# A change to a kernel

A Trainium2 kernel in raw Bass. Each change is traced through the code before it is run; then its result is given, and at the end why.

## The inputs

From the reference program:

~~~python
D_MODEL = 1024
BATCH = 1
SEQ = 256
DEPTH = 2
HEAD_DIM = 64
N_HEADS_A = 4
N_HEADS_B = 4
N_HEADS_C = 4
N_HEADS_D = 4
WA = N_HEADS_A * HEAD_DIM
WB = N_HEADS_B * HEAD_DIM
WC = N_HEADS_C * HEAD_DIM
WD = N_HEADS_D * HEAD_DIM
MIX_WIDTH = WA + WB + WC + WD
DIFF_HALF = HEAD_DIM // 2
Q_BLOCK = 128
MOBA_BLOCK = 256
MOBA_TOPK = 3
DSA_Q_RANK = 128
DSA_KV_RANK = 128
IDX_HEADS = 4
IDX_DIM = 64
DSA_TOPK_MAX = 256
T5_BUCKETS = 32
T5_MAX_DIST = 128
N_BIAS_HEADS = N_HEADS_A + N_HEADS_B + N_HEADS_D
D_FF = 2816
CONV_WIDTH = 3
EPS = 1e-6
NEG = -1e30
SPLIT_SIZES = (WA, WA, WA,
               WB, WB, WB,
               WC, WC, WC, N_HEADS_C, WC,
               DSA_Q_RANK, DSA_KV_RANK, IDX_DIM, IDX_HEADS)
IN_COLS = sum(SPLIT_SIZES)
kernel_name = "hybrid_parallel_heads_diff_moba_fox_dsa_convffn"
_drawn_inputs = setup_inputs
def setup_inputs(seed: int = 0) -> dict:
    key = jax.random.key(seed)
    ks = jax.random.split(key, 20)
    f32 = jnp.float32
    def nrm(k, shape, scale):
        return jax.random.normal(k, shape, f32) * scale
    return {
        "x": nrm(ks[0], (BATCH, SEQ, D_MODEL), 1.0),
        "c": nrm(ks[1], (BATCH, D_MODEL), 1.0),
        "w_ada": nrm(ks[2], (DEPTH, D_MODEL, 6 * D_MODEL), D_MODEL ** -0.5),
        "b_ada": nrm(ks[3], (DEPTH, 6 * D_MODEL), 0.02),
        "norm1_gain": 1.0 + nrm(ks[4], (DEPTH, D_MODEL), 0.02),
        "w_in": nrm(ks[5], (DEPTH, D_MODEL, IN_COLS), D_MODEL ** -0.5),
        "f_bias": 2.0 + nrm(ks[6], (DEPTH, N_HEADS_C), 0.5),
        "diff_lambda": nrm(ks[7], (DEPTH, 4, DIFF_HALF), 0.1),
        "diff_subln_gain": 1.0 + nrm(ks[8], (DEPTH, HEAD_DIM), 0.02),
        "w_dq_up": nrm(ks[9], (DEPTH, DSA_Q_RANK, WD), DSA_Q_RANK ** -0.5),
        "w_didx_q": nrm(ks[10], (DEPTH, DSA_Q_RANK, IDX_HEADS * IDX_DIM), DSA_Q_RANK ** -0.5),
        "w_dkv_up": nrm(ks[11], (DEPTH, DSA_KV_RANK, 2 * WD), DSA_KV_RANK ** -0.5),
        "w_out": nrm(ks[12], (DEPTH, MIX_WIDTH, D_MODEL), MIX_WIDTH ** -0.5),
        "t5_table": nrm(ks[13], (T5_BUCKETS, N_BIAS_HEADS), 0.5),
        "norm2_gain": 1.0 + nrm(ks[14], (DEPTH, D_MODEL), 0.02),
        "w_ffn_up": nrm(ks[15], (DEPTH, D_MODEL, 2 * D_FF), D_MODEL ** -0.5),
        "ffn_conv_w": nrm(ks[16], (DEPTH, CONV_WIDTH, 2 * D_FF), CONV_WIDTH ** -0.5),
        "ffn_conv_b": nrm(ks[17], (DEPTH, 2 * D_FF), 0.02),
        "w_ffn_down": nrm(ks[18], (DEPTH, D_FF, D_MODEL), D_FF ** -0.5),
        "final_gain": 1.0 + nrm(ks[19], (D_MODEL,), 0.02),
    }
def setup_inputs(seed=0):
    import zlib
    import numpy as np
    out = dict(_drawn_inputs(seed))
    spreads = {}
    factors = {'norm1_gain': 4.199,
     'diff_lambda': 3.941,
     'diff_subln_gain': 7.942,
     'norm2_gain': 2.919,
     'ffn_conv_b': 3.515,
     'final_gain': 2.887}
    for name, (base, spread) in spreads.items():
        noise = np.random.default_rng([zlib.crc32(name.encode()), seed]).standard_normal(out[name].shape)
        drawn = base * np.exp(spread * noise) if base else spread * noise
        out[name] = __import__('jax').numpy.asarray(drawn.astype(out[name].dtype))
    for name, factor in factors.items():
        out[name] = (out[name] * factor).astype(out[name].dtype)
    return out
~~~

## The kernel

This version passes the check below. Parts that the changes do not touch are left out, as marked.

~~~python
import math
from contextlib import ExitStack
import concourse.bass as bass
import numpy as np
from concourse import mybir
F32 = mybir.dt.float32
F32R = mybir.dt.float32r
ACT = mybir.ActivationFunctionType
ALU = mybir.AluOpType
AX = mybir.AxisListType
P = 128
EPS = 1e-6
BIG = 1e30
TAKEN = -3e38
D_MODEL, SEQ, DEPTH, D_FF = 1024, 256, 2, 2816
HEAD, HALF, HEADS = 64, 32, 4
GROUP = HEADS * HEAD
KT = D_MODEL // P
TT = SEQ // P
UC = 256
FT = D_FF // P
STEPS = FT // 2
BUCKETS, T5_MAX = 32, 128
TOPK = min(256, SEQ // 4)
C_FC = 9 * GROUP
IN_COLS = C_FC + HEADS + GROUP + 2 * P + HEAD + HEADS
TAIL = IN_COLS - C_FC
T_GC, T_LAT = HEADS, HEADS + GROUP
T_KIDX = T_LAT + 2 * P
T_WIDX = T_KIDX + HEAD
IN_UNITS = [("tail", 512, TAIL - 512), ("tail", 256, 256), ("tail", 0, 256)]
NARROW = TAIL - 512
IN_UNITS += [(what, g, UC) for g in range(3) for what in "qkv"]
NI = len(IN_UNITS)
NO = D_MODEL // UC
PER_LAYER = NI + NO + 3 * STEPS
RAW = 3
MAPS = [(0, h, c) for h in range(4) for c in range(2)] + [(g, h, 0) for g in (1, 2, 3) for h in range(4)]
NM = len(MAPS)
SCALE = [HALF ** -0.5, HEAD ** -0.5, HEAD ** -0.5, HEAD ** -0.5]
# ... lines 41 to 43 left out
VROWS = [64 + 2 * FT, 4 * FT, 2 * FT + KT]
def bucket_rows():
    y = np.arange(384)
    dist = SEQ - 1 - y
    exact = BUCKETS // 2
    d = np.maximum(dist, 0)
    ratio = np.maximum(d, 1).astype(np.float32) / np.float32(exact)
    large = exact + (np.log(ratio) / np.float32(math.log(T5_MAX / exact)) * np.float32(BUCKETS - exact)).astype(np.int32)
    bucket = np.where(d < exact, d, np.minimum(large, BUCKETS - 1))
    rows = np.zeros((BUCKETS + 1, 384), np.float32)
    rows[bucket, y] = dist >= 0
    rows[BUCKETS] = dist < 0
    return rows
NA = 6 * D_MODEL // UC
SETUP_ADA = NA // 3
def mlp_pair(l, j):
    return [("pair", l + 1, 2)] if l + 1 < DEPTH and j == 0 else []
def mlp_ada(l, j):
    first = 4 + 2 * j
    return [("ada", l + 1, u) for u in range(first, first + 2)] if l + 1 < DEPTH and first < NA else []
# ... lines 64 to 78 left out
def layer_schedule(l):
# ... lines 80 to 85 left out
    at = [0]
    def next_sum():
        if len(summed) == 2 or not late:
            s.extend(("column",) + e[1:] for e in summed[:1 if late else 2])
            del summed[:1 if late else 2]
        if late:
            summed.append(late.pop(0))
            s.append(summed[-1])
    def values(ms):
        for m in ms:
            s.append(("values", m))
            if m % 4 == 3:
                s.append(("heads", m // 4))
            if m == 7:
                s.append(("subln", 0))
            if m == 9:
                s.append(("subln_end", 0))
    def maps(n):
        nonlocal scored, turned
        for m in scored:
            s.append(("probs", m))
        values(turned)
        turned = scored
        scored = list(range(at[0], min(at[0] + n, NM)))
        at[0] += len(scored)
        if scored:
            s.append(("scores", scored[0]))
        for m in scored:
            s.append(("softmax", m))
    for k in range(KT):
        s += [("unit", 0, k, k + 1), ("unit", 1, k, k + 1)]
    s += [("evac", 0), ("evac", 1), ("narrow", 0)]
    s += pairs[0:1]
    s += [("flip", 0)] if l == 0 else []
    s += [("split_hi", 3), ("latents_norm", 0), ("split_lo", 3), ("unit", 2, 0, 4)]
    s += [("pair_turn",) + e[1:] for e in pairs[0:1]]
    s += pairs[1:2]
    s += [("unit", 2, 4, KT), ("evac", 2), ("latents", 0)]
    s += [("pair_turn",) + e[1:] for e in pairs[1:2]]
    next_sum()
    s += [("split_hi", 4), ("split_lo", 4)]
    s += [("split_hi", 5), ("split_lo", 5), ("forget", 0)]
    for i in range(3, NI):
        s += [("unit", i, 0, KT), ("evac", i)]
        if i == 3:
            s.append(("latents_up", 0))
        if i == 4:
            s += [("forget_up", 0), ("index", 0), ("index", 1)]
        if i == 5:
            s += [("index", 2), ("index", 3)]
        s.append(("split_hi", i + RAW))
        if i >= 5:
            maps(2)
        next_sum()
        if i != NI - 1:
            s.append(("split_lo", i + RAW))
        if i >= 5:
            s += choose[:2 if i in (6, 7) else 1]
            choose = choose[2 if i in (6, 7) else 1:]
    s.append(("turn", 0))
    maps(2)
    s.append(("split_lo", NI + 2))
    s.append(("unit", NI, 0, 2))
    next_sum()
    s.append(("turn", 1))
    maps(2)
    s += [("unit", NI, 2, 4), ("unit", NI + 1, 0, 4)]
    next_sum()
    maps(2)
    s += [("turn", 2), ("unit", NI + 2, 0, 4)]
    next_sum()
    maps(0)
    s += [("unit", NI, 4, 6)]
    maps(0)
    s += [("unit", NI + 1, 4, 6), ("turn", 3), ("unit", NI + 2, 4, 6)]
    next_sum()
    assert not late and not summed
    if l + 1 < DEPTH:
        s.append(("pair", l + 1, 0))
    for i in range(NI, NI + NO):
        s.append(("unit", i, 6 if i < NI + 3 else 0, KT))
        if i == NI and l + 1 < DEPTH:
            s.append(("pair_turn", l + 1, 0))
        if i + RAW < NI + NO + 2:
            s.append(("split_hi", i + RAW))
        s.append(("resid", i - NI))
        if i > NI:
            s.append(("mean", i - NI - 1))
        if i + RAW < NI + NO + 2:
            s.append(("split_lo", i + RAW))
    s.append(("mean", NO - 1))
    return s
def trunk(nc, x, c, w_ada, b_ada, norm1_gain, w_in, f_bias, diff_lambda, diff_subln_gain, w_dq_up,
          w_didx_q, w_dkv_up, w_out, t5_table, norm2_gain, w_ffn_up, ffn_conv_w, ffn_conv_b,
          w_ffn_down, final_gain, buckets, out):
    DIRECT = direct_units()
    DSLOTS = 3
    direct_at = {u: a for a, u in enumerate(DIRECT)}
    schedules = [layer_schedule(l) for l in range(DEPTH)]
    lam_init = [0.8 - 0.6 * math.exp(-0.3 * l) for l in range(DEPTH)]
    with ExitStack() as ctx:
        def sb(name, shape, dt=F32):
            return ctx.enter_context(nc.sbuf_tensor(name, shape, dt))
        def sem(name):
            return ctx.enter_context(nc.semaphore(name))
        bank = [ctx.enter_context(nc.psum_tensor(f"bank{i}", [P, 512], F32)) for i in range(8)]
# ... lines 192 to 194 left out
        direct = [sb(f"direct{i}", [P, KT * UC]) for i in range(DSLOTS)]
# ... lines 196 to 212 left out
        cond = sb("cond", [P, KT, 32])
# ... lines 214 to 242 left out
        toeplitz = nc.dram_tensor("toeplitz", (3 * HEADS, 384), F32, kind="Internal").ap()
# ... lines 244 to 260 left out
        FLIP_BANKS = [2, 3, 4, 5, 6, 2]
# ... lines 262 to 266 left out
        raw_in = [sem(f"raw_in{i}") for i in range(RAW)]
        direct_in = [sem(f"direct_in{i}") for i in range(DSLOTS)]
        small_in = sem("small_in")
        x_in = sem("x_in")
# ... lines 271 to 274 left out
        bias_in = sem("bias_in")
        flip_ready = sem("flip_ready")
        flip_read = sem("flip_read")
        c_in = sem("c_in")
        c_turned = sem("c_turned")
        table_in = sem("table_in")
        diag_up = sem("diag_up")
        vec_turned = sem("vec_turned")
        x_turned = sem("x_turned")
        cond_ready = sem("cond_ready")
        lam_sem = sem("lam_sem")
        tab_ready = sem("tab_ready")
        lam_exp = sem("lam_exp")
        vec_in = sem("vec_in")
        tap_ready = sem("tap_ready")
        out_part = [sem(f"out_part{t}") for t in range(TT)]
        hi_done = sem("hi_done")
        lo_done = sem("lo_done")
        unit_used = sem("unit_used")
        direct_used = sem("direct_used")
        ada_summed = sem("ada_summed")
        ada_added = sem("ada_added")
        mod_ready = sem("mod_ready")
        mod_done = sem("mod_done")
        ada_rows = sem("ada_rows")
        ada_turned = sem("ada_turned")
        x_new = sem("x_new")
        squares = sem("squares")
        ms_ready = sem("ms_ready")
        ms_inv = sem("ms_inv")
        rooted = sem("rooted")
        diagonal_ready = sem("diagonal_ready")
        rstd_ready = sem("rstd_ready")
        scaled = sem("scaled")
        act_hi_ready = sem("act_hi_ready")
        act_lo_ready = sem("act_lo_ready")
        in_read = sem("in_read")
        narrow_turned = sem("narrow_turned")
        narrow_read = sem("narrow_read")
        lat_root = sem("lat_root")
        lat_ready = sem("lat_ready")
        latT_ready = sem("latT_ready")
        latT_read = sem("latT_read")
# ... lines 318 to 358 left out
        def unit_no(l, i):
            return PER_LAYER * l + i
        def vector_rows(l, t):
            return 2 * FT if (l, t) == (1, 2) else VROWS[t]
        def wait_raw(eng, n):
            eng.wait_ge(raw_in[n % RAW], 16 * (n // RAW + 1))
        def wait_used(eng, a):
            if DIRECT[a][1:] in sum_no and DIRECT[a][0] == "ada":
                eng.wait_ge(ada_summed, sum_no[DIRECT[a][1:]] + 1)
            else:
                eng.wait_ge(direct_used, product_no[DIRECT[a]] + 1)
        def direct_value(a):
            return 16 * sum(3 if DIRECT[b][0] == "dsa" else 1 for b in range(a % DSLOTS, a + 1, DSLOTS))
        def unit_bank(i):
            return bank[i % 2 if i < NI else i - NI]
        def ada_no(l, u):
            return NA * l + u
        def unit_width(i):
            return IN_UNITS[i][2] if i < NI else UC
        def unit_shape(i):
            return KT * unit_width(i)
        pair_no, sum_no = {}, {}
        for u in range(0, SETUP_ADA, 2):
            pair_no[(0, u)] = len(pair_no)
        for l in range(DEPTH):
            for e in schedules[l] + [e for j in range(STEPS) for e in mlp_pair(l, j) + mlp_ada(l, j)]:
                if e[0] == "pair":
                    pair_no[e[1:]] = len(pair_no)
                elif e[0] == "ada":
                    sum_no[e[1:]] = len(sum_no)
        product_no = {}
        for e in DIRECT:
            if e[0] == "dsa" or e[1:] not in sum_no:
                product_no[e] = len(product_no)
        SC = HEADS + NM
        turn_order = []
        for st, i in [e[:2] for e in schedules[0]]:
            if st == "probs":
                turn_order.append(("probs", i))
            elif st == "turn":
                turn_order += [("turn", i, 0)]
        NT = len(turn_order)
        turn_no = {k: n for n, k in enumerate(turn_order)}
        act_frees, dve_frees, freed_by = 0, 0, []
        for n, k in enumerate(turn_order):
            if k[0] == "turn":
                freed_by.append(("lo", k[1]))
            elif n % 2 == 0:
                act_frees += 1
                freed_by.append(("act", act_frees))
            else:
                dve_frees += 1
                freed_by.append(("dve", dve_frees))
        def wait_turned(eng, l, n, slack=0):
            kind, k = freed_by[n]
            if kind == "act":
                eng.wait_ge(pt_act, act_frees * l + k)
            elif kind == "dve":
                eng.wait_ge(pt_dve, dve_frees * l + k)
            else:
                eng.wait_ge(turn_lo, 4 * l + k + 1)
        block = ctx.enter_context(nc.Block())
        @block.sync
        def _(sp):
            def rows(t, first, src, n):
                sp.dma_start(rows_in[first:first + n, :, t, :], src.rearrange("l (r n) -> r l n", n=P)).then_inc(
                    rows_sem[min(t, 1)], 16)
            def load_direct(a):
                kind, l, u = DIRECT[a]
                if a >= DSLOTS:
                    wait_used(sp, a - DSLOTS)
                slot = direct[a % DSLOTS]
                if kind == "ada":
                    sp.dma_start(slot[:, :].rearrange("p (k n) -> p k n", k=KT),
                                 w_ada[l].rearrange("(k p) n -> p k n", p=P)[:, :, u * UC:(u + 1) * UC]).then_inc(
                        direct_in[a % DSLOTS], 16)
                else:
                    sp.dma_start(slot[:, 0:256], w_dq_up[l]).then_inc(direct_in[a % DSLOTS], 16)
                    sp.dma_start(slot[:, 256:512], w_didx_q[l]).then_inc(direct_in[a % DSLOTS], 16)
                    sp.dma_start(slot[:, 512:1024], w_dkv_up[l]).then_inc(direct_in[a % DSLOTS], 16)
            def load_unit(l, i):
                n = unit_no(l, i)
# ... lines 441 to 452 left out
            def load_mlp(l, o, what, j):
                n = unit_no(l, NI + NO + o)
                sp.wait_ge(lo_done, n - RAW + 1)
                dst = raw[n % RAW]
                if what == "down":
                    src = w_ffn_down[l, j * UC:(j + 1) * UC, :].rearrange("(f p) n -> p f n", p=P)
                    dst = dst[:, :].rearrange("p (f n) -> p f n", f=2)
                else:
                    c0 = j * UC + (D_FF if what == "value" else 0)
                    src = w_ffn_up[l].rearrange("(k p) n -> p k n", p=P)[:, :, c0:c0 + UC]
                    dst = dst[:, :].rearrange("p (k n) -> p k n", k=KT)
                sp.dma_start(dst, src).then_inc(raw_in[n % RAW], 16)
# ... lines 465 to 528 left out
            sp.wait_ge(stored, 16 * TT)
        @block.gpsimd
        def _(pool):
            nc.gpsimd.memset(ident[:, :], 0.0)
            nc.gpsimd.memset(reverse[:, :], 0.0)
            nc.gpsimd.memset(upto[:, :], 1.0)
            nc.gpsimd.memset(mean_w[:, :], 1.0 / D_MODEL)
            nc.gpsimd.memset(one[:, :], 1.0)
            nc.gpsimd.memset(minus_half[:, :], -0.5)
            nc.gpsimd.memset(ones[:, :], 1.0)
            nc.gpsimd.memset(half[:, :], 0.5).then_inc(consts, 1)
            pool.wait_ge(consts, 1)
            nc.gpsimd.affine_select(out=ident[:, :], in_=ident[:, :], compare_op=ALU.not_equal, fill=1.0, base=0,
                                    pattern=[[-1, P]], channel_multiplier=1)
            nc.gpsimd.affine_select(out=upto[:, :], in_=upto[:, :], compare_op=ALU.is_ge, fill=0.0, base=0,
                                    pattern=[[1, SEQ]], channel_multiplier=-1).then_inc(consts, 1)
            nc.gpsimd.affine_select(out=reverse[:, :], in_=reverse[:, :], compare_op=ALU.not_equal, fill=1.0,
                                    base=1 - P, pattern=[[1, P]], channel_multiplier=1).then_inc(consts, 1)
            def ada_sum(l, u):
                a, n = direct_at[("ada", l, u)], sum_no[(l, u)]
                w = direct[a % DSLOTS]
                pool.wait_ge(direct_in[a % DSLOTS], direct_value(a))
                nc.gpsimd.tensor_tensor(w[:, :].rearrange("p (k n) -> p k n", k=KT),
                                        w[:, :].rearrange("p (k n) -> p k n", k=KT),
                                        cond[:, :, 0:1].to_broadcast([P, KT, UC]), ALU.mult).then_inc(ada_added, 1)
                for step in range(1, 3):
                    pool.wait_ge(ada_added, 3 * n + step)
                    m = KT * UC >> step
                    nc.gpsimd.tensor_tensor(w[:, 0:m], w[:, 0:m], w[:, m:2 * m], ALU.add).then_inc(ada_added, 1)
                pool.wait_ge(ada_added, 3 * n + 3)
                pool.wait_ge(ada_turned, ada_no(l, u) - 1)
                half = slice((u % 2) * UC, (u % 2 + 1) * UC)
                nc.gpsimd.tensor_tensor(ada_row[:, half], w[:, 0:UC], w[:, UC:2 * UC], ALU.add).then_inc(ada_summed, 1)
            def inverse_root(n):
                pool.wait_ge(ms_inv, n + 1)
                nc.gpsimd.tensor_tensor(root[:, :], root[:, :], minus_half[:, :], ALU.pow).then_inc(rooted, 1)
            inverse_root(0)
            for l in range(DEPTH):
                if l:
                    inverse_root(2 * l)
                for e in schedules[l]:
                    if e[0] == "ada":
                        ada_sum(e[1], e[2])
                    elif e[0] == "latents_norm":
                        pool.wait_ge(lat_inv, l + 1)
                        nc.gpsimd.tensor_tensor(lat_ss[:, :], lat_ss[:, :], half[:, 0:4], ALU.pow).then_inc(lat_root, 1)
                    elif e[0] == "subln":
                        pool.wait_ge(sub_ss, l + 1)
                        nc.gpsimd.tensor_tensor(nrm[:, :], nrm[:, :], half[:, :], ALU.pow).then_inc(sub_root, 1)
                    elif e[0] == "forget":
                        pool.wait_ge(lf_ready, l + 1)
                        nc.gpsimd.tensor_copy(lf_wide, fz[:, 3, :].unsqueeze(2).to_broadcast([P, TT * HEADS, P])).then_inc(
                            lfw_ready, 1)
                    elif e[0] == "choose" and e[1] == 0:
                        pool.wait_ge(idx_acc, 2 * HEADS * (l + 1))
                        nc.gpsimd.affine_select(out=score[:, 0::2, :], in_=score[:, 0::2, :], compare_op=ALU.is_ge,
                                                fill=-BIG, base=0, pattern=[[0, 2], [-1, P]],
                                                channel_multiplier=1).then_inc(score_masked, 1)
                    elif e[0] == "forget_up":
                        for h in range(HEADS):
                            pool.wait_ge(ck_ready, HEADS * l + h + 1)
                            nc.gpsimd.affine_select(out=own_bias[:, h, 0::2, :], in_=own_bias[:, h, 0::2, :],
                                                    compare_op=ALU.is_ge, fill=BIG, base=0,
                                                    pattern=[[0, 2], [-1, P]], channel_multiplier=1).then_inc(
                                own_ready, 1)
                    elif e[0] == "softmax" and MAPS[e[1]][0] == 2:
                        h = MAPS[e[1]][1]
                        pool.wait_ge(chosen, l + 1)
                        if l == 0 and h == 0:
                            pool.wait_ge(flip_read, 6)
                        pool.wait_ge(low_ready, 2 * (NM * l + e[1]) + 2)
                        nc.gpsimd.tensor_tensor(own_bias[:, h, 0, :], score[:, 0, :], bias[:, 2 * HEADS + h, P:2 * P],
                                                ALU.add)
# ... lines 602 to 610 left out
        def _(pe):
            def product3(dst, lhs, rhs, first, last, check=False):
                (lh, ll), (rh, rl) = lhs, rhs
                pe.matmul(dst, lh, rh, start=first, stop=False, skip_group_check=check)
                pe.matmul(dst, lh, rl, start=False, stop=False, skip_group_check=check)
                return pe.matmul(dst, ll, rh, start=False, stop=last, skip_group_check=check)
            def ada(l, u):
                if (l, u) != (0, 0):
                    pe.wait_ge(mod_ready, ada_no(l, u))
                for half in range(2):
                    a = direct_at[("ada", l, u + half)]
                    pe.wait_ge(direct_in[a % DSLOTS], direct_value(a))
                    w = direct[a % DSLOTS][:, :].rearrange("p (k n) -> p k n", k=KT)
                    for i in range(2):
# ... lines 625 to 629 left out
            def ada_turn(l, u):
                pe.wait_ge(ada_rows, pair_no[(l, u)] + 1)
                for ct in range(4):
                    mm = pe.transpose(bank[7][:, ct * P:(ct + 1) * P], ada_row[:, ct * P:(ct + 1) * P], ident[:, :])
                mm.then_inc(ada_turned, 2)
            def ada_columns(l, u, n):
                pe.wait_ge(mod_ready, ada_no(l, u))
                pe.wait_ge(ada_summed, sum_no[(l, u)] + n)
                for ct in range(2 * n):
                    c0 = (u % 2) * UC + ct * P
                    mm = pe.matmul(bank[7][:, ct:ct + 1], ada_row[:, c0:c0 + P], ones[:, 0:1], start=True, stop=True)
                mm.then_inc(ada_turned, n)
                turned[0] = ada_no(l, u + n)
            turned = [SETUP_ADA]
            def mean_of(n, p):
                pe.wait_ge(squares, 4 * n + p + 1)
                if n and p == 0:
                    pe.wait_ge(mod_ready, turned[0])
                for k in (2 * p, 2 * p + 1):
                    for t in range(TT):
                        mm = pe.matmul(bank[7][:, t:t + 1], wide[:, k, t * P:(t + 1) * P], mean_w[:, :],
                                       start=(k == 0 and t == 0), stop=(k == KT - 1), skip_group_check=True)
                if p == KT // 2 - 1:
                    mm.then_inc(ms_ready, 1)
            def spread(n):
                for t in range(TT):
                    pe.wait_ge(diagonal_ready, TT * n + t + 1)
                    mm = pe.matmul(rstd[:, t * P:(t + 1) * P], ones[:, :], diagonal[:, t, :], start=True, stop=True,
                                   skip_group_check=True)
                mm.then_inc(rstd_ready, 1)
            def mean_square(n):
                for p in range(KT // 2):
                    mean_of(n, p)
                spread(n)
            def unit_product(l, i, bk, wait_act=None, k0=0, k1=KT):
# ... lines 665 to 669 left out
                if width < P:
                    for k in range(k0, k1):
                        if wait_act is not None:
                            pe.wait_ge(act_lo_ready, wait_act + k + 1)
                        mm = product3(bk[0:width, 0:SEQ], (wh[:, k, :], wl[:, k, :]), (act_hi[:, k, :], act_lo[:, k, :]),
# ... lines 675 to 677 left out
                for k in range(k0, k1):
                    for t in range(2):
                        if wait_act is not None and t == 0:
                            pe.wait_ge(act_lo_ready, wait_act + k + 1)
                        s = slice(t * P, (t + 1) * P)
# ... lines 683 to 690 left out
            def turn_rows(b, c0, l, t):
                n = vector_rows(l, t)
                return pe.transpose(bank[b][:, c0:c0 + n], rows_in[0:n, l, t, :], ident[0:n, 0:n])
# ... lines 694 to 747 left out
            for l in range(DEPTH):
# ... lines 749 to 751 left out
                for e in schedules[l]:
# ... lines 753 to 802 left out
                    elif st == "latents_up":
                        pe.wait_ge(latT_read, 2 * l + 2)
                        a = direct_at[("dsa", l, 0)]
                        pe.wait_ge(direct_in[a % DSLOTS], direct_value(a))
                        w = direct[a % DSLOTS]
                        for b, c0, src in ((2, 0, 0), (3, 256, 0), (4, 512, 1)):
# ... lines 809 to 878 left out
                def up(j, which):
                    o = 0 if j == 0 and which == 0 else 1 if j == 0 else 3 * j - 1 + which
                    if j > 0:
                        pe.wait_ge(conv_read, 2 * (STEPS * l + j - 1) + which + 1)
                    mm = unit_product(l, NI + NO + o, bank[which], KT * (norm + 1) if j == 0 and which == 0 else None)
                    mm.then_inc(unit_used, 1)
# ... lines 885 to 916 left out
                    for k in range(4):
                        mm = pe.transpose(bank[2 * q + t][:, k * P:(k + 1) * P], final[:, 4 * q + k, t * P:(t + 1) * P],
                                          ident[:, :])
                    mm.then_inc(finT_ready, 1)
        @block.scalar
        def _(act):
            def split_hi(n, width=UC):
                wait_raw(act, n)
                if n >= RAW:
                    act.wait_ge(unit_used, n - RAW + 1)
                nc.scalar.activation(w_hi[n % RAW][:, 0:KT * width], raw[n % RAW][:, 0:KT * width],
                                     ACT.Copy).then_inc(hi_done, 1)
            def squares_of(n):
                for p in range(KT // 2):
                    act.wait_ge(x_new, 4 * n + p + 1)
                    nc.scalar.activation(wide[:, 2 * p:2 * p + 2, :], xT[:, 2 * p:2 * p + 2, :], ACT.Square).then_inc(
                        squares, 1)
            def take_rows(l, u):
                wait_used(act, direct_at[("ada", l, u)])
                wait_used(act, direct_at[("ada", l, u + 1)])
                nc.scalar.activation(ada_row[:, :], bank[7][:, :], ACT.Copy).then_inc(ada_rows, 1)
            def modulated(n, l, shift):
                for k in range(KT):
                    act.wait_ge(scaled, KT * n + k + 1)
                    nc.scalar.activation(act_hi[:, k, :], wide[:, k, :], ACT.Identity,
                                         bias=mod[:, l, shift + k:shift + k + 1]).then_inc(act_hi_ready, 1)
            act.wait_ge(c_turned, 1)
            nc.scalar.activation(cond[:, :, :], bank[0][:, 0:KT].unsqueeze(2).to_broadcast([P, KT, 32]),
                                 ACT.Silu).then_inc(cond_ready, 1)
            act.wait_ge(diag_up, 1)
            nc.scalar.activation(diag[:, :], bank[6][0:3 * HEADS, 0:384], ACT.Copy, scale=-1.0).then_inc(diag_ready, 1)
            act.wait_ge(vec_turned, 1)
            nc.scalar.activation(vec[:, :, 0:VROWS[0]], bank[1][:, 0:DEPTH * P].rearrange(
                "p (l r) -> p l r", l=DEPTH)[:, :, 0:VROWS[0]], ACT.Copy).then_inc(vec_in, 1)
            take_rows(0, 0)
            squares_of(0)
            act.wait_ge(vec_turned, 2)
            for l in range(DEPTH):
                for t in (1, 2):
                    n, c0 = vector_rows(l, t), P * (2 * l + t - 1)
                    nc.scalar.activation(vec[:, l, P * t:P * t + n], bank[0][:, c0:c0 + n], ACT.Copy).then_inc(vec_in, 1)
            take_rows(0, 2)
            take_rows(0, 4)
            act.wait_ge(lam_sem, 1)
            nc.scalar.activation(lam_ex[:, :], lam_ex[:, :], ACT.Exp).then_inc(lam_exp, 1)
            for i in range(2):
                split_hi(i, unit_width(i))
            take_rows(0, 6)
            for l in range(DEPTH):
                if l > 0:
                    squares_of(2 * l)
                modulated(2 * l, l, 0)
                split_hi(unit_no(l, 2), unit_width(2))
                for e in schedules[l]:
                    st, i = e[0], e[1]
                    if st == "split_hi":
                        split_hi(unit_no(l, i), unit_width(i))
                    elif st == "flip":
                        for n, b in enumerate(FLIP_BANKS):
                            act.wait_ge(flip_ready, n + 1)
                            nc.scalar.activation(bias[:, 2 * n:2 * n + 2, :],
                                                 bank[b][:, :].rearrange("p (h k) -> p h k", h=2), ACT.Copy).then_inc(
                                flip_read, 1)
                    elif st == "narrow":
                        act.wait_ge(narrow_turned, l + 1)
                        nc.scalar.activation(tail[:, :, TAIL - NARROW:TAIL], bank[6][:, 0:TT * NARROW].rearrange(
                            "p (t n) -> p t n", t=TT), ACT.Copy).then_inc(narrow_read, 1)
                    elif st == "pair_turn":
                        take_rows(e[1], e[2])
                    elif st == "evac":
                        kind, g, width = IN_UNITS[i]
                        act.wait_ge(unit_used, unit_no(l, i) + 1)
                        src = bank[i % 2][:, 0:2 * width].rearrange("p (t n) -> p t n", t=2)
                        if width < P:
                            nc.scalar.activation(narrow, bank[i % 2][0:width, 0:SEQ], ACT.Copy).then_inc(in_read, 1)
                        elif kind == "tail":
                            nc.scalar.activation(tail[:, :, g:g + width], src, ACT.Copy).then_inc(in_read, 1)
                        elif kind == "v":
                            nc.scalar.activation(v_sb[:, g, :, :], src, ACT.Copy).then_inc(in_read, 1)
                        else:
                            nc.scalar.activation(qkT[:, g, "qk".index(kind), :, :], src, ACT.Copy,
                                                 scale=-SCALE[g] if kind == "q" else 1.0).then_inc(in_read, 1)
                    elif st == "latents_norm":
                        act.wait_ge(narrow_read, l + 1)
                        nc.scalar.activation(ki_twice, tail[:, :, T_KIDX:T_KIDX + HEAD].unsqueeze(2).to_broadcast(
                            [P, TT, 2, HEAD]), ACT.Copy).then_inc(ki_ready, 1)
                    elif st == "latents":
# ... lines 1004 to 1007 left out
                    elif st == "latents_up":
                        two = lambda b: bank[b][:, :].rearrange("p (t n) -> p t n", t=2)
                        act.wait_ge(up_ready, 3 * l + 1)
                        nc.scalar.activation(qkT[:, 3, 0, :, :], two(2), ACT.Copy, scale=-SCALE[3]).then_inc(up_read, 1)
                        act.wait_ge(up_ready, 3 * l + 2)
                        nc.scalar.activation(qiT[:, :, :], two(3), ACT.Copy,
                                             scale=HEAD ** -0.5 * HEADS ** -0.5).then_inc(up_read, 1)
                        act.wait_ge(up_ready, 3 * l + 3)
                        nc.scalar.activation(qkT[:, 3, 1, :, :], two(4), ACT.Copy).then_inc(up_read, 1)
                        wait_used(act, direct_at[("dsa", l, 0)])
                        nc.scalar.activation(v_sb[:, 3, :, :], two(5), ACT.Copy).then_inc(up_read, 1)
                    elif st == "forget":
                        act.wait_ge(fz_ready, 2 * l + 2)
                        nc.scalar.activation(fz[:, 1, :], fz[:, 1, :], ACT.Exp, scale=-1.0).then_inc(fe_ready, 1)
                        nc.scalar.activation(gate_c, gate_c, ACT.Tanh,
                                             scale=0.5).then_inc(gate_exp, 1)
                        act.wait_ge(fe_ready, 2 * l + 1)
                        nc.scalar.activation(fz[:, 1, :], fz[:, 1, :], ACT.Ln, bias=one[:, :]).then_inc(fe_ready, 1)
# ... lines 1026 to 1032 left out
                    elif st == "forget_up":
                        act.wait_ge(cum_ready, 2 * l + 1)
                        nc.scalar.activation(ncq[:, :], bank[7][:, 128:128 + TT * HEADS], ACT.Copy,
                                             scale=-1.0).then_inc(ncq_ready, 1)
                        act.wait_ge(ncq_ready, l + 1)
                        act.wait_ge(cum_ready, 2 * l + 2)
                        for h in range(HEADS):
                            ck = bank[4 + h // 2][:, (h % 2) * SEQ:(h % 2 + 1) * SEQ]
                            nc.scalar.activation(own_bias[:, h, 0, :], ck[:, 0:P], ACT.Identity, bias=ncq[:, h:h + 1])
                            nc.scalar.activation(own_bias[:, h, 1:3, :], ck.rearrange("p (b k) -> p b k", b=2),
                                                 ACT.Identity, bias=ncq[:, HEADS + h:HEADS + h + 1]).then_inc(ck_ready, 1)
                    elif st == "softmax":
                        m = NM * l + i
# ... lines 1046 to 1073 left out
                def last_tap(j, which):
                    o = which if j == 0 else 3 * j - 1 + which
                    act.wait_ge(unit_used, first + o + 1)
                    if j > 0:
                        act.wait_ge(prod_done, STEPS * l + j)
                    for f in range(2):
                        ch = which * FT + 2 * j + f
                        nc.scalar.activation(conv[:, which, f, :], bank[which][:, f * SEQ:(f + 1) * SEQ], ACT.Identity,
                                             scale=vec[:, l, V_W2 + ch:V_W2 + ch + 1],
                                             bias=vec[:, l, V_CB + ch:V_CB + ch + 1]).then_inc(tap_ready, 1)
                for j in range(STEPS):
                    if j < STEPS - 1:
                        split_hi(first + 3 * j + 2)
                    last_tap(j, 0)
                    for e in mlp_pair(l, j):
                        take_rows(e[1], e[2])
                    if j < STEPS - 1:
                        split_hi(first + 3 * j + 3)
                    last_tap(j, 1)
                    act.wait_ge(conv_read, 2 * (STEPS * l + j) + 1)
                    nc.scalar.activation(silu, conv[:, 0, :, :], ACT.Silu).then_inc(silu_ready, 1)
                    split_hi(first + (3 * j + 4 if j < STEPS - 1 else 3 * STEPS - 1))
                    act.wait_ge(prod_done, STEPS * l + j + 1)
                    if j > 0:
                        act.wait_ge(unit_used, first + 3 * j + 2)
                    nc.scalar.activation(mlp_hi[:, :, :], prod, ACT.Copy).then_inc(mlp_hi_ready, 1)
                if l + 1 < DEPTH:
                    for i in range(2):
                        split_hi(unit_no(l + 1, i), unit_width(i))
            squares_of(2 * DEPTH)
            act.wait_ge(rooted, 2 * DEPTH + 1)
            for q in range(2):
                act.wait_ge(finT_ready, 2 * q + 2)
                nc.scalar.activation(x_tok[:, 1, 512 * q:512 * q + 512], bank[2 * q + 1][:, :], ACT.Identity,
                                     scale=root[:, 1:2]).then_inc(out_part[1], 1)
        @block.vector
        def _(dve):
            count = [0]
            def own(ins):
                count[0] += 1
                ins.then_inc(dve_own, 1)
                dve.wait_ge(dve_own, count[0])
            def split_lo(n, width=UC):
                dve.wait_ge(hi_done, n + 1)
                s = slice(0, KT * width)
                nc.vector.tensor_tensor(w_lo[n % RAW][:, s], raw[n % RAW][:, s], w_hi[n % RAW][:, s].bitcast(F32),
                                        ALU.subtract).then_inc(lo_done, 1)
            def mean_plus(n):
                dve.wait_ge(ms_ready, n + 1)
                nc.vector.tensor_scalar(root[:, :], bank[7][:, 0:TT], EPS, None, ALU.add).then_inc(ms_inv, 1)
            def inverse(n):
                mean_plus(n)
                dve.wait_ge(rooted, n + 1)
                for t in range(TT):
                    nc.vector.tensor_scalar(diagonal[:, t, :], ident[:, :], root[:, t:t + 1], None,
                                            ALU.mult).then_inc(diagonal_ready, 1)
            def modulated(n, l, which):
                dve.wait_ge(rstd_ready, n + 1)
                shift = 3 * KT * which
                def low_half(k):
                    dve.wait_ge(act_hi_ready, KT * n + k + 1)
                    nc.vector.scalar_tensor_tensor(act_lo[:, k, :], wide[:, k, :], mod[:, l, shift + k:shift + k + 1],
                                                   act_hi[:, k, :].bitcast(F32), ALU.add, ALU.subtract).then_inc(
                        act_lo_ready, 1)
                for k in range(KT):
                    nc.vector.scalar_tensor_tensor(wide[:, k, :], xT[:, k, :], amp[:, which, k:k + 1], rstd,
                                                   ALU.mult, ALU.mult).then_inc(scaled, 1)
                    if k >= 2:
                        low_half(k - 2)
                low_half(KT - 2)
                low_half(KT - 1)
            def residual(l, gate, p, src):
                for k in range(2):
                    kt = 2 * p + k
                    ins = nc.vector.scalar_tensor_tensor(xT[:, kt, :], src[:, k * SEQ:(k + 1) * SEQ],
                                                         mod[:, l, gate * KT + kt:gate * KT + kt + 1], xT[:, kt, :],
                                                         ALU.mult, ALU.add)
                ins.then_inc(x_new, 1)
            def take_mod(l, u):
                n = ada_no(l, u + 2)
                dve.wait_ge(ada_turned, n)
                s = slice(2 * u, 2 * u + 4)
                nc.vector.tensor_reduce(mod[:, l, s], bank[7][:, :].rearrange("p (c g r) -> p c g r", g=4, r=32)[:, :, :, 0],
                                        AX.X, ALU.add).then_inc(mod_ready, 2)
                dve.wait_ge(mod_ready, n)
                nc.vector.tensor_tensor(mod[:, l, s], mod[:, l, s], vec[:, l, V_BADA + 2 * u:V_BADA + 2 * u + 4],
                                        ALU.add).then_inc(mod_done, 1)
            def take_columns(l, u, n):
                dve.wait_ge(ada_turned, ada_no(l, u + n))
                nc.vector.tensor_tensor(mod[:, l, 2 * u:2 * (u + n)], bank[7][:, 0:2 * n],
                                        vec[:, l, V_BADA + 2 * u:V_BADA + 2 * (u + n)], ALU.add).then_inc(mod_ready, n)
            def wait_mod(n):
                dve.wait_ge(mod_ready, n)
                dve.wait_ge(mod_done, sum(ada_no(*p) < n for p in pair_no))
            def amplitudes(l, which):
                v = V_N2 if which else V_N1
                own(nc.vector.scalar_tensor_tensor(amp[:, which, :], mod[:, l, KT * (3 * which + 1):KT * (3 * which + 2)],
                                                   1.0, vec[:, l, v:v + KT], ALU.add, ALU.mult))
# ... lines 1172 to 1197 left out
            for l in range(DEPTH):
# ... lines 1199 to 1204 left out
                for e in schedules[l]:
# ... lines 1206 to 1232 left out
                    elif st == "forget":
                        dve.wait_ge(in_read, NI * l + 3)
                        own(nc.vector.tensor_tensor(fz[:, 0, :].rearrange("p (t h) -> p t h", t=TT), tail[:, :, 0:HEADS],
                                                    fb[:, l, :].unsqueeze(1).to_broadcast([P, TT, HEADS]), ALU.add))
                        nc.vector.scalar_tensor_tensor(fz[:, 1, :], fz[:, 0, :], -1.0, fz[:, 0, :], ALU.mult, ALU.max).then_inc(fz_ready, 1)
                        nc.vector.tensor_scalar(fz[:, 2, :], fz[:, 0, :], 0.0, None, ALU.min).then_inc(fz_ready, 1)
                        dve.wait_ge(fe_ready, 2 * l + 2)
# ... lines 1240 to 1242 left out
                    elif st == "index":
                        for h in (i,):
# ... lines 1245 to 1247 left out
                            for t, b in ((0, slice(0, 1)), (1, slice(1, 3))):
                                w = tail[:, t, T_WIDX + h:T_WIDX + h + 1]
                                if h == 0:
                                    nc.vector.tensor_scalar(score[:, b, :], relu[0][:, b, :], w, None,
                                                            ALU.mult).then_inc(idx_acc, 1)
                                else:
                                    nc.vector.scalar_tensor_tensor(score[:, b, :], relu[h % 2][:, b, :], w,
                                                                   score[:, b, :], ALU.mult, ALU.add).then_inc(idx_acc, 1)
                    elif st == "choose":
                        if i == 0:
# ... lines 1258 to 1262 left out
                        if i == TOPK // 8 - 1:
                            nc.vector.tensor_scalar(score[:, :, :], score[:, :, :], TAKEN / 2, BIG, ALU.is_gt,
                                                    ALU.mult).then_inc(chosen, 1)
                    elif st == "softmax":
                        g, h, comp = MAPS[i]
# ... lines 1268 to 1293 left out
                    elif st == "heads":
# ... lines 1295 to 1300 left out
                        ins = nc.vector.tensor_tensor(dst, o, r, ALU.mult)
                        ins.then_inc(o_read, 1)
                        if i < 2:
                            dve.wait_ge(o_read, 5 * l + i + 1)
# ... lines 1305 to 1309 left out
                        elif g == 2:
                            dve.wait_ge(o_read, 5 * l + i + 1)
                            nc.vector.tensor_tensor(heads_out[:, 2, :, :], heads_out[:, 2, :, :], gate_c,
                                                    ALU.mult).then_inc(group_ready, 1)
                        else:
                            dve.wait_ge(o_read, 5 * l + i + 1)
# ... lines 1316 to 1323 left out
                    elif st == "subln_end":
# ... lines 1325 to 1328 left out
                        nc.vector.tensor_tensor(a_heads, a_heads, gain64[:, l, :].unsqueeze(1).to_broadcast(
                            [P, TT * HEADS, HEAD]), ALU.mult).then_inc(group_ready, 1)
                    elif st == "turn":
                        n = turn_no[("turn", i, 0)]
# ... lines 1333 to 1346 left out
                def taps(j, which):
                    dve.wait_ge(tap_ready, 4 * (STEPS * l + j) + 2 * which + 2)
                    for tap, lag in ((V_W1, 1), (V_W0, 2)):
                        for f in range(2):
# ... lines 1351 to 1355 left out
                            if lag == 1:
                                ins.then_inc(dve_own, 1)
                                count[0] += 1
                        if lag == 1:
                            dve.wait_ge(dve_own, count[0])
                    ins.then_inc(conv_read, 1)
                for j in range(STEPS):
                    if j < STEPS - 1:
# ... lines 1364 to 1371 left out
                    dve.wait_ge(conv_read, 2 * (STEPS * l + j) + 2)
                    nc.vector.tensor_tensor(prod, silu, conv[:, 1, :, :], ALU.mult).then_inc(prod_done, 1)
                    split_lo(first + (3 * j + 4 if j < STEPS - 1 else 3 * STEPS - 1))
                    dve.wait_ge(mlp_hi_ready, STEPS * l + j + 1)
# ... lines 1376 to 1381 left out
                for p in range(KT // 2):
# ... lines 1383 to 1387 left out
                    if l + 1 == DEPTH:
                        dve.wait_ge(x_new, 4 * 2 * DEPTH + p + 1)
                        for k in (2 * p, 2 * p + 1):
                            nc.vector.tensor_scalar(final[:, k, :], xT[:, k, :], vec[:, 0, V_FIN + k:V_FIN + k + 1], None,
                                                    ALU.mult).then_inc(fin_ready, 1)
                if l + 1 < DEPTH:
                    split_lo(unit_no(l + 1, 1), unit_width(1))
            mean_plus(2 * DEPTH)
            dve.wait_ge(rooted, 2 * DEPTH + 1)
            for q in range(2):
                dve.wait_ge(finT_ready, 2 * q + 1)
                nc.vector.tensor_scalar(x_tok[:, 0, 512 * q:512 * q + 512], bank[2 * q][:, :], root[:, 0:1], None,
                                        ALU.mult).then_inc(out_part[0], 1)
def kernel(**inputs):
    import concourse.bacc as bacc
# ... lines 1403 to 1409 left out
    args = [nc.dram_tensor(n, a.shape, mybir.dt.from_np(a.dtype), kind="ExternalInput").ap() for n, a in arrays.items()]
    args.append(nc.dram_tensor("out_0", (1, SEQ, D_MODEL), F32, kind="ExternalOutput").ap())
# ... lines 1412 to 1415 left out
~~~

## The check

Each version is built for the chip and then run in the instruction-level simulator with its race detector on. The run must end, and the outputs must be finite and agree with the reference within bounds. A version can fail by a data race, a semaphore race, a deadlock, NaN or inf, wrong values, a read of memory that it has not written, or a refusal by the build. The simulator fills memory that was never written with NaN and refuses most reads of bytes that still belong to an earlier tile. The race detector takes semaphore waits and drains, with what follows from them, as order. Queue order serves between TensorE's matmuls and transposes, except in the row-tile case below; on another engine it does not order a compute instruction's write after an earlier compute instruction's read, whatever the distance. It also counts as data races, when nothing orders them, two engines on one PSUM bank and 32-partition quadrant, reads included; two matmuls from different row tiles of one tiling mode into one bank and quadrant; and two Pool instructions in which different Q7 cores both read or both write the same 16 partitions, the cores being counted from each operand's start partition. A wait on an engine's compute instruction covers its earlier compute instructions. Most reads of SBUF or PSUM bytes last written under another tensor's name are refused, padding included.

## Change 1, to the kernel above

~~~diff
--- before.py
+++ after.py
@@ -122,7 +122,6 @@
     s += pairs[1:2]
     s += [("unit", 2, 4, KT), ("evac", 2), ("latents", 0)]
     s += [("pair_turn",) + e[1:] for e in pairs[1:2]]
-    next_sum()
     s += [("split_hi", 4), ("split_lo", 4)]
     s += [("split_hi", 5), ("split_lo", 5), ("forget", 0)]
     for i in range(3, NI):
@@ -136,7 +135,8 @@
         s.append(("split_hi", i + RAW))
         if i >= 5:
             maps(2)
-        next_sum()
+        for n in range(2 if i in (3, 4, 5, 7) else 1 if i < NI - 1 else 0):
+            next_sum()
         if i != NI - 1:
             s.append(("split_lo", i + RAW))
         if i >= 5:
@@ -150,15 +150,12 @@
     s.append(("turn", 1))
     maps(2)
     s += [("unit", NI, 2, 4), ("unit", NI + 1, 0, 4)]
-    next_sum()
     maps(2)
     s += [("turn", 2), ("unit", NI + 2, 0, 4)]
-    next_sum()
     maps(0)
     s += [("unit", NI, 4, 6)]
     maps(0)
     s += [("unit", NI + 1, 4, 6), ("turn", 3), ("unit", NI + 2, 4, 6)]
-    next_sum()
     assert not late and not summed
     if l + 1 < DEPTH:
         s.append(("pair", l + 1, 0))
@@ -293,6 +290,8 @@
         unit_used = sem("unit_used")
         direct_used = sem("direct_used")
         ada_summed = sem("ada_summed")
+        ada_scaled = sem("ada_scaled")
+        pool_scaled = sem("pool_scaled")
         ada_added = sem("ada_added")
         mod_ready = sem("mod_ready")
         mod_done = sem("mod_done")
@@ -386,6 +385,8 @@
                     pair_no[e[1:]] = len(pair_no)
                 elif e[0] == "ada":
                     sum_no[e[1:]] = len(sum_no)
+        scaled_no = {k: n for n, k in enumerate(k for k in sum_no if k[1] % 2)}
+        multiplied_no = {k: n for n, k in enumerate(k for k in sum_no if k not in scaled_no)}
         product_no = {}
         for e in DIRECT:
             if e[0] == "dsa" or e[1:] not in sum_no:
@@ -547,15 +548,20 @@
             def ada_sum(l, u):
                 a, n = direct_at[("ada", l, u)], sum_no[(l, u)]
                 w = direct[a % DSLOTS]
-                pool.wait_ge(direct_in[a % DSLOTS], direct_value(a))
-                nc.gpsimd.tensor_tensor(w[:, :].rearrange("p (k n) -> p k n", k=KT),
-                                        w[:, :].rearrange("p (k n) -> p k n", k=KT),
-                                        cond[:, :, 0:1].to_broadcast([P, KT, UC]), ALU.mult).then_inc(ada_added, 1)
+                if (l, u) in scaled_no:
+                    pool.wait_ge(ada_scaled, scaled_no[(l, u)] + 1)
+                else:
+                    pool.wait_ge(direct_in[a % DSLOTS], direct_value(a))
+                    nc.gpsimd.tensor_tensor(w[:, :].rearrange("p (k n) -> p k n", k=KT),
+                                            w[:, :].rearrange("p (k n) -> p k n", k=KT),
+                                            cond[:, :, 0:1].to_broadcast([P, KT, UC]), ALU.mult).then_inc(pool_scaled, 1)
+                    pool.wait_ge(pool_scaled, multiplied_no[(l, u)] + 1)
                 for step in range(1, 3):
-                    pool.wait_ge(ada_added, 3 * n + step)
+                    if step > 1:
+                        pool.wait_ge(ada_added, 2 * n + step - 1)
                     m = KT * UC >> step
                     nc.gpsimd.tensor_tensor(w[:, 0:m], w[:, 0:m], w[:, m:2 * m], ALU.add).then_inc(ada_added, 1)
-                pool.wait_ge(ada_added, 3 * n + 3)
+                pool.wait_ge(ada_added, 2 * n + 2)
                 pool.wait_ge(ada_turned, ada_no(l, u) - 1)
                 half = slice((u % 2) * UC, (u % 2 + 1) * UC)
                 nc.gpsimd.tensor_tensor(ada_row[:, half], w[:, 0:UC], w[:, UC:2 * UC], ALU.add).then_inc(ada_summed, 1)
@@ -935,6 +941,14 @@
                 wait_used(act, direct_at[("ada", l, u)])
                 wait_used(act, direct_at[("ada", l, u + 1)])
                 nc.scalar.activation(ada_row[:, :], bank[7][:, :], ACT.Copy).then_inc(ada_rows, 1)
+            def ada_scale(l, u):
+                a = direct_at[("ada", l, u)]
+                w = direct[a % DSLOTS]
+                act.wait_ge(direct_in[a % DSLOTS], direct_value(a))
+                for k in range(KT):
+                    ins = nc.scalar.activation(w[:, k * UC:(k + 1) * UC], w[:, k * UC:(k + 1) * UC], ACT.Identity,
+                                               scale=cond[:, k, 0:1])
+                ins.then_inc(ada_scaled, 1)
             def modulated(n, l, shift):
                 for k in range(KT):
                     act.wait_ge(scaled, KT * n + k + 1)
@@ -977,6 +991,8 @@
                             nc.scalar.activation(bias[:, 2 * n:2 * n + 2, :],
                                                  bank[b][:, :].rearrange("p (h k) -> p h k", h=2), ACT.Copy).then_inc(
                                 flip_read, 1)
+                    elif st == "ada":
+                        ada_scale(e[1], e[2])
                     elif st == "narrow":
                         act.wait_ge(narrow_turned, l + 1)
                         nc.scalar.activation(tail[:, :, TAIL - NARROW:TAIL], bank[6][:, 0:TT * NARROW].rearrange(
@@ -1097,6 +1113,9 @@
                     if j > 0:
                         act.wait_ge(unit_used, first + 3 * j + 2)
                     nc.scalar.activation(mlp_hi[:, :, :], prod, ACT.Copy).then_inc(mlp_hi_ready, 1)
+                    for e in mlp_ada(l, j):
+                        if e[1:] in scaled_no:
+                            ada_scale(e[1], e[2])
                 if l + 1 < DEPTH:
                     for i in range(2):
                         split_hi(unit_no(l + 1, i), unit_width(i))
~~~

### Trace

1. The hunks in order.
   - `layer_schedule`, first: one `next_sum()` before the unit loop is removed.
   - Unit loop: one call per unit becomes two at i = 3, 4, 5, 7, one at i = 6, 8, 9, 10, none at i = 11.
   - After the loop: three calls are removed. The call after `("unit", NI, 0, 2)` stays.
   - New semaphores `ada_scaled` and `pool_scaled`.
   - New tables `scaled_no` (keys with odd u) and `multiplied_no` (the rest).
   - Pool `ada_sum`: odd units wait on `ada_scaled`, even units still multiply. `ada_added` goes from three counts per unit to two.
   - ACT gains `ada_scale`: eight in-place activations on a direct slot, scale `cond[:, k, 0:1]`.
   - ACT schedule loop: an `"ada"` branch calls `ada_scale`.
   - ACT feed-forward loop: `ada_scale` for each `mlp_ada` entry found in `scaled_no`.

2. Does the new call count still meet `assert not late and not summed`? The list that fills `late` is left out, but the printed parts fix it for layer 0. NA = 6*1024/256 = 24 and SETUP_ADA = 8, so setup takes units 0 to 7 through `take_rows(0, 0)` to `take_rows(0, 6)`. The schedule emits `pairs[0:1]` and `pairs[1:2]`, which are units 8 to 11. Units 12 to 23 remain, twelve of them. The new calls are 2+2+2+1+2+1+1+1 = 12 in the loop plus one after it, 13. Calls 1 and 2 only append; calls 3 to 12 each emit a column and append; call 13 finds `late` empty and flushes two. The assert holds. The old code made 14 calls, the last one idle.

3. Does a column now reach bank 7 earlier against the forget data there? Call 3 emits the first column. In the old code it fell at i = 4, after `("forget_up", 0)`. In the new code calls 1 and 2 fall at i = 3 and call 3 is again at i = 4 after `forget_up`. The first column keeps its place. PE's `ada_columns` still waits for `mod_ready` and `ada_summed`.

4. `ada_added` accounting. For n = 0, step 1 increments to 1, step 2 waits for 2*0+2-1 = 1 and increments to 2, and the last add waits for 2. For n = 1 the values are 3 and 4, with waits 3 and 4. For the last unit, n = 31 (12 units in layer 0 and 20 from `mlp_ada`), the waits are 63 and 64 and the total is 64. Between the multiply and the first halving add on an even unit stands `pool.wait_ge(pool_scaled, multiplied_no + 1)`. That order is closed, including the Q7 cores, each of which keeps its own partitions anyway.

5. Operands of `ada_scale`. The slot is F32 `[P, 2048]`, each slice is `[128, 256]`, and the scale is a `[128, 1]` SBUF operand. The Trainium skill's ScalarE page allows a per-partition pointer scale for ACTIVATE. `cond` was written by ACT under `cond_ready`, long before and with many waits between. Each activation covers different columns, so the eight do not touch one another. The slot was filled by DMA, and `act.wait_ge(direct_in[a % DSLOTS], direct_value(a))` covers that. The operands are legal.

6. Which units does each engine scale? Pool decides by parity:
   `if (l, u) in scaled_no: pool.wait_ge(ada_scaled, ...)`, `else:` wait on `direct_in` and multiply.
   ACT in the feed-forward loop decides the same way: `if e[1:] in scaled_no: ada_scale(e[1], e[2])`. For j = 0 that gives (1, 5) only, for j = 9 (1, 23) only. These match.
   ACT in the schedule loop does not: `elif st == "ada": ada_scale(e[1], e[2])`, with no parity test, and the body of `ada_scale` has none either. Do even units occur among the schedule's `"ada"` events?

7. Test of that question. If `late` held only odd units, the even units 12, 14 and so on would need a pair event. A pair covers u and u+1 together, and the printed layer schedule emits only `pairs[0:1]`, `pairs[1:2]` and `("pair", l + 1, 0)`. The waits agree: `pool.wait_ge(ada_turned, ada_no(l, u) - 1)` counts every unit one by one, and `c0 = (u % 2) * UC` selects either half of `ada_row`. The call count in step 2 also fits twelve units. So even units 12, 14, 16, 18, 20, 22 of layer 0 are schedule events.

8. Follow unit (0, 12), the first one, at i = 3. Let a = `direct_at[("ada", 0, 12)]`.
   - Pool: (0, 12) is not in `scaled_no`. It waits for `direct_in[a % DSLOTS]` at `direct_value(a)`, then reads and writes all 2048 columns of `direct[a % DSLOTS]`.
   - ACT: it waits for the same semaphore at the same value, then reads and writes the same 2048 columns in eight pieces, then increments `ada_scaled` to 1.
   Pool waits for nothing from ACT on this unit, and ACT waits for neither `pool_scaled` nor `ada_summed`. The `direct_in` wait releases both at once. Nothing orders the two in-place updates, and nothing orders ACT against Pool's halving adds on columns 0:1024.

9. Does some indirect order close it? ACT's earlier schedule waits order it after PE and DVE work, never after Pool's multiply for this slot. Pool's earlier waits do not place it after ACT's scale. The engines are independent processors, as the Trainium skill's architecture page says, so the race stands.

10. Consequences further on. For (0, 13) Pool waits for `ada_scaled` >= `scaled_no[(0, 13)] + 1` = 1, which the scale of unit 12 already meets. Pool may therefore add unit 13's slot while ACT scales it, a second race. The SP reload of unit 12's slot waits only for `ada_summed`, so it can also overlap ACT's scaling. Even when the timing is benign, even units are multiplied by the conditioning twice, which would give wrong modulation values in layer 0 where ACT's scaling comes before Pool's adds.

11. Slot order and deadlock. `direct_units` is left out, so the position of the dsa load against units 12 and 13 cannot be checked. Nothing printed shows a cycle: ACT's new wait depends on the DMA, and the DMA depends on earlier slot releases.

12. Weighing. The space does not grow, the assert holds and the new operands are legal. The certain fault is the double in-place access by ACT and Pool to the direct slot of (0, 12), unordered on every schedule and met before any output can be compared. Wrong values would only come behind it. The forecast is a data race.

Verdict before the run: it fails with a data race (chance of passing: 3 in 100).

### Result

The version failed with a data race.

~~~text
RaceCondition: Single-core race (core 0)
READ(direct1) without proper synchronization with prior op WRITE(direct1) which is Pool instruction #20, but this READ is only synchronized with Pool instructions through #18.
Prior Instruction I-395 :  PL TensorTensor wait:S[direct_in1]>=80 out=[dt.float32@direct1_set:[[2048, 128], [1, 2048]]] in=[dt.float32@direct1_set:[[2048, 128], [1, 2048]], dt.float32@cond_set:[[256, 128], [32, 8], [0, 256]]] op=AluOpType.mult  update:S[pool_scaled]++1
Current Instruction I-6953 : ACT Activation wait:S[direct_in1]>=80 out=[dt.float32@direct1_set:[[2048, 128], [1, 256]]] in=[dt.float32@direct1_set:[[2048, 128], [1, 256]], 0, dt.float32@cond_set:[[256, 128], [1, 1]], 0] func=ActivationFunctionType.Identity 
~~~

## Trying a fix

Steps 6 and 8 found this: Pool #20 (I-395) is the multiply counted by `pool_scaled`, and ACT I-6953 is a slice of `ada_scale`, both released by `direct_in1` >= 80. ACT is ordered only through Pool #18. The schedule branch needs the feed-forward loop's `scaled_no` test.

~~~diff
--- before.py
+++ after.py
@@ -993,5 +993,6 @@
                                 flip_read, 1)
                     elif st == "ada":
-                        ada_scale(e[1], e[2])
+                        if e[1:] in scaled_no:
+                            ada_scale(e[1], e[2])
                     elif st == "narrow":
                         act.wait_ge(narrow_turned, l + 1)
~~~

Each unit now has one multiplier, and `ada_scaled` rises once per odd unit, matching `scaled_no`. SP reloads an odd slot after `ada_summed`, which follows Pool's `ada_scaled` wait and hence ACT's scaling. The remaining risk is a deadlock: ACT now blocks on direct loads, and SP's order of those loads among the raw ones is left out. In the printed schedule, ACT's waits need only earlier events, so passing is more likely. Chance of passing: 77 in 100.

The patched version passed the check.

The pass confirms the guard, and with it the order of calls and the counts, in the simulator; the patched version was not run on a chip. It cures the fault: each unit that `ada_sum` handles now has one scaling engine, and no wait was added. It gives up nothing of the split by parity. The forecast's deadlock doubt rested on SP's left-out load order, and the pass settles it here. The other printed call of `ada_scale`, in the feed-forward loop, already had the test, and on Pool the test stands inside `ada_sum`.

## Why change 1 failed

The deciding rule is in the check: without an order that follows from waits or drains, two engines' accesses to the same SBUF bytes, at least one of them a write, are a data race, and a DMA wait shared by both engines does not order them against each other. Before the change Pool alone scaled and summed these slots in place.

A chip would meet this race too. The Trainium skill's architecture page calls unsynchronised concurrent access by independent engines a real hazard.

The trace in hindsight. The forecast was right. Step 6 decided it by setting the two ACT call sites side by side, and steps 7 and 8 followed the question to the pair that the message reports.

Step 11, and the `late` list in step 7, touched left-out lines; the message settles that a Pool-multiplied unit also reached ACT. The 13 calls, the early `ada_scaled` release for (0, 13) and the 64 total of `ada_added` recount correctly. The patched version keeps the new call order and counts, so its pass settles the assert and deadlock doubts in the simulator. It has neither step 10's early release nor its double scaling.

To carry over. When a change splits one in-place job between two engines by a predicate, check that every path to the job on both engines tests that predicate, at the call site or in the called body, and count the increments that an unguarded site adds to the hand-off semaphore.
